# A change to a kernel

A Trainium2 kernel in raw Bass. Each change is traced through the code before it is run; then its result is given, and at the end why.

## The inputs

From the reference program:

~~~python
D_MODEL = 1024
BATCH = 1
SEQ = 1024
DEPTH = 1
CHUNK = 64
Q_BLOCK = 128
HEAD_DIM = 64
DA_HEADS = 4
DA_VDIM = 2 * HEAD_DIM
DA_QK_WIDTH = DA_HEADS * 2 * HEAD_DIM
DA_WIDTH = DA_HEADS * DA_VDIM
SB_HEADS = 8
SB_WIDTH = SB_HEADS * HEAD_DIM
MIX_WIDTH = DA_WIDTH + SB_WIDTH
IN_WIDTH = 2 * DA_QK_WIDTH + DA_WIDTH + 3 * SB_WIDTH
ROPE_THETA = 500000.0
ROPE_DIM = HEAD_DIM // 4
PEER_HEADS = 8
PEER_QDIM = 256
PEER_HALF = PEER_QDIM // 2
N_KEYS = 128
N_EXPERTS = N_KEYS * N_KEYS
PEER_TOPK = 16
PEER_TOKEN_BLOCK = 128
EPS = 1e-6
kernel_name = "hybrid_diffattn_stickbreaking_peer"
_drawn_inputs = setup_inputs
def setup_inputs(seed: int = 0) -> dict:
    key = jax.random.key(seed)
    ks = jax.random.split(key, 12)
    f32 = jnp.float32
    nrm = lambda k, shp, sc: jax.random.normal(k, shp, f32) * sc
    return {
        "x": nrm(ks[0], (BATCH, SEQ, D_MODEL), 1.0),
        "norm1_g": 1.0 + nrm(ks[1], (DEPTH, D_MODEL), 0.02),
        "w_in": nrm(ks[2], (DEPTH, D_MODEL, IN_WIDTH), D_MODEL ** -0.5),
        "da_qk_norm_g": 1.0 + nrm(ks[3], (DEPTH, 2, HEAD_DIM), 0.02),
        "da_lambda": nrm(ks[4], (DEPTH, 4, HEAD_DIM), 0.1),
        "da_subln_g": 1.0 + nrm(ks[5], (DEPTH, DA_VDIM), 0.02),
        "w_out": nrm(ks[6], (DEPTH, MIX_WIDTH, D_MODEL), MIX_WIDTH ** -0.5),
        "norm2_g": 1.0 + nrm(ks[7], (DEPTH, D_MODEL), 0.02),
        "peer_wq": nrm(ks[8], (DEPTH, D_MODEL, PEER_HEADS * PEER_QDIM), D_MODEL ** -0.5),
        "peer_keys": nrm(ks[9], (DEPTH, PEER_HEADS, 2, N_KEYS, PEER_HALF), PEER_HALF ** -0.5),
        "peer_u": nrm(ks[10], (DEPTH, N_EXPERTS, D_MODEL), D_MODEL ** -0.5),
        "peer_v": nrm(ks[11], (DEPTH, N_EXPERTS, D_MODEL), PEER_HEADS ** -0.5),
    }
def setup_inputs(seed=0):
    import zlib
    import numpy as np
    out = dict(_drawn_inputs(seed))
    spreads = {}
    factors = {'da_lambda': 126.824, 'da_subln_g': 2.898, 'norm2_g': 4.259}
    for name, (base, spread) in spreads.items():
        noise = np.random.default_rng([zlib.crc32(name.encode()), seed]).standard_normal(out[name].shape)
        drawn = base * np.exp(spread * noise) if base else spread * noise
        out[name] = __import__('jax').numpy.asarray(drawn.astype(out[name].dtype))
    for name, factor in factors.items():
        out[name] = (out[name] * factor).astype(out[name].dtype)
    return out
~~~

## The kernel

This version passes the check below. Parts that the changes do not touch are left out, as marked.

~~~python
import concourse.bass as bass
from concourse import mybir
from contextlib import ExitStack
F = mybir.dt.float32
R = mybir.dt.float32r
U32 = mybir.dt.uint32
ACT = mybir.ActivationFunctionType
ALU = mybir.AluOpType
AX = mybir.AxisListType
P = 128
T = 1024
D = 1024
C = D // P
TB = T // P
HALF = 512
PEER_HEADS = 8
K = 16
NK = 128
PICKS = PEER_HEADS * K
GB = 2
# ... lines 21 to 23 left out
def project(nc, a_hi, a_lo, ident, cos_d, sin_d, x_d, norm_g_d, w_d, qk_g_d, qT_d, kT_d, v_d):
    G = 6
    ITEMS = 8
    HD = 64
    NH = HALF // HD
    ROT = HD // 4 // 2
    with ExitStack() as c:
        def sb(name, shape, dt=F):
            return c.enter_context(nc.sbuf_tensor(name, shape, dt))
        def sem(name):
            return c.enter_context(nc.semaphore(name))
# ... lines 35 to 87 left out
        def _(sp):
# ... lines 89 to 106 left out
            sp.dma_start(gain[:, :], norm_g_d.unsqueeze(0).to_broadcast([P, D])).then_inc(small_in, 16)
            sp.dma_start(qk_gain[:, :, :], qk_g_d.unsqueeze(0).to_broadcast([P, 2, HD])).then_inc(small_in, 16)
# ... lines 109 to 126 left out
        def _(pool):
            pool.memset(neg_half[:, :], -0.5).then_inc(const_ok, 1)
            pool.wait_ge(const_ok, 1)
            def split_low(g, part):
                s = slice(2 * part, 2 * part + 2)
                pool.wait_ge(w_hi_ok, 4 * g + part + 1)
                pool.tensor_tensor(w_lo[:, g % 2, s], w_raw[:, s], w_hi[:, g % 2, s].bitcast(F),
                                   ALU.subtract).then_inc(w_lo_ok, 1)
# ... lines 135 to 150 left out
        def _(act):
            def split_high(g, part):
# ... lines 153 to 156 left out
                act.activation(w_hi[:, g % 2, s], w_raw[:, s], ACT.Copy).then_inc(w_hi_ok, 1)
            def take_block(tb):
                act.wait_ge(tr_ok, tb + 1)
                act.activation(a_hi[:, :, tb * P:(tb + 1) * P], tr_ps[:, tb % 2], ACT.Copy).then_inc(hi_ok, 1)
# ... lines 161 to 176 left out
            for g in range(G):
                for k in range(ITEMS):
# ... lines 179 to 185 left out
                    else:
                        slot = out_slot(stored)
                        act.wait_ge(pr_ok, n + 1)
                        act.activation(slot, pr_ps[:, n % 4], ACT.Copy,
                                       scale=HD ** -0.5 if g == 3 else 1.0).then_inc(st_ok, 1)
# ... lines 191 to 193 left out
                if g in (1, 2):
                    for pair in range(4):
                        for half in range(2):
                            slot = out_slot(stored)
                            act.wait_ge(qt_ok, 4 * (g - 1) + pair + 1)
                            act.activation(slot, tr_ps[:, pair % 2, 4 * half:4 * half + 4],
                                           ACT.Copy).then_inc(st_ok, 1)
                            stored += 1
        @block.vector
        def _(dve):
            def low(tb):
                dve.wait_ge(hi_ok, tb + 1)
                s = slice(tb * P, (tb + 1) * P)
                dve.tensor_tensor(a_lo[:, :, s], tr_ps[:, tb % 2], a_hi[:, :, s].bitcast(F),
                                  ALU.subtract).then_inc(lo_ok, 1)
# ... lines 209 to 214 left out
            for tb in range(TB + 1):
                if tb < TB:
                    dve.wait_ge(rstd_ok, tb + 1)
                    dve.scalar_tensor_tensor(out=x[:, tb % 4], in0=x[:, tb % 4], scalar=rstd[:, tb:tb + 1],
                                             in1=gain[:, :], op0=ALU.mult, op1=ALU.mult).then_inc(xs_ok, 1)
# ... lines 220 to 224 left out
            for g in range(2):
# ... lines 226 to 231 left out
                dve.tensor_scalar(qk_ss[:, g], qk_ss[:, g], 1.0 / HD, EPS, ALU.mult, ALU.add).then_inc(qvar_ok, 1)
                dve.wait_ge(qrstd_ok, g + 1)
                flat = qk[:, g].rearrange("p b (h d) -> p (b h) d", d=HD)
                dve.tensor_tensor(flat, flat, qk_rstd[:, g].rearrange("p b h -> p (b h)").unsqueeze(2)
                                  .to_broadcast([P, TB * NH, HD]), ALU.mult).then_inc(scaled, 1)
                dve.wait_ge(scaled, g + 1)
                dve.tensor_tensor(flat, flat, qk_gain[:, g].unsqueeze(1).to_broadcast([P, TB * NH, HD]),
                                  ALU.mult).then_inc(gained, 1)
                dve.wait_ge(gained, g + 1)
                for part in range(2):
# ... lines 242 to 253 left out
                    dve.tensor_tensor(t[3], q1, si, ALU.mult).then_inc(rot_mul, 1)
# ... lines 255 to 258 left out
        def _(pe):
# ... lines 260 to 266 left out
            def item(g, k):
# ... lines 268 to 273 left out
                if g in (3, 4):
                    wide = slice((k % 2) * HALF, (k % 2) * HALF + HALF)
# ... lines 276 to 302 left out
def route(nc, a_hi, a_lo, x_first, ident, x_d, w_out_d, norm_g_d, wq_d, keysT_d, h_d, score_d):
# ... lines 304 to 306 left out
    with ExitStack() as c:
        def sb(name, shape, dt=F):
            return c.enter_context(nc.sbuf_tensor(name, shape, dt))
        def sem(name):
            return c.enter_context(nc.semaphore(name))
# ... lines 312 to 325 left out
        sc_ps = c.enter_context(nc.psum_tensor("sc_ps", [P, 2, 4, NK], F))
# ... lines 327 to 352 left out
        def _(sp):
# ... lines 354 to 366 left out
            sp.dma_start(gain[:, :], norm_g_d.unsqueeze(0).to_broadcast([P, D])).then_inc(small_in, 16)
# ... lines 368 to 374 left out
            for n in range(SCORED):
# ... lines 376 to 381 left out
                sp.dma_start(score_d[4 * half:4 * half + 4, :, key * NK:(key + 1) * NK]
# ... lines 383 to 387 left out
        def _(pool):
            pool.memset(neg_half[:, :], -0.5).then_inc(const_ok, 1)
            pool.wait_ge(const_ok, 1)
            def split_low(g):
                for part in range(4):
                    s = slice(2 * part, 2 * part + 2)
                    pool.wait_ge(w_hi_ok, g)
                    pool.tensor_tensor(w_lo[:, g % 2, s], w_raw[:, s], w_hi[:, g % 2, s].bitcast(F),
                                       ALU.subtract).then_inc(w_lo_ok, 1)
            for part in (0, 2):
                s = slice(2 * part, 2 * part + 2)
                pool.wait_ge(first_hi, part + 1)
                pool.tensor_tensor(w_lo[:, 0, s], w_raw[:, s], w_hi[:, 0, s].bitcast(F),
                                   ALU.subtract).then_inc(first_lo[part], 1)
# ... lines 402 to 411 left out
        def _(act):
            def split_high(g):
# ... lines 414 to 416 left out
                act.activation(w_hi[:, g % 2], w_raw[:, :, :], ACT.Copy).then_inc(w_hi_ok, 1)
# ... lines 418 to 423 left out
            def take_block(tb):
                act.wait_ge(tr_ok, tb + 1)
                act.activation(a_hi[:, :, tb * P:(tb + 1) * P], tr_ps[:, :, :], ACT.Copy).then_inc(hi_ok, 1)
            for part in range(4):
                s = slice(2 * part, 2 * part + 2)
                act.wait_ge(first_in[part], 16)
                act.activation(w_hi[:, 0, s], w_raw[:, s], ACT.Copy).then_inc(first_hi, 1)
# ... lines 431 to 438 left out
            for n in range(SCORED):
# ... lines 440 to 442 left out
                act.activation(qT[:, n % 2], pr_ps[:, n % 4], ACT.Copy).then_inc(q_ok, 1)
# ... lines 444 to 446 left out
        def _(dve):
# ... lines 448 to 452 left out
            def mean(tb):
                dve.wait_ge(ss_ok, tb + 1)
                dve.tensor_scalar(ss[:, tb:tb + 1], ss[:, tb:tb + 1], 1.0 / D, EPS, ALU.mult,
                                  ALU.add).then_inc(var_ok, 1)
            def scale(tb):
                dve.wait_ge(rstd_ok, tb + 1)
                dve.scalar_tensor_tensor(out=x_first[:, tb] if tb < GB else xs[:, tb % 2], in0=h[:, tb],
                                         scalar=rstd[:, tb:tb + 1], in1=gain[:, :], op0=ALU.mult,
                                         op1=ALU.mult).then_inc(xs_ok, 1)
            def low(tb):
                dve.wait_ge(hi_ok, tb + 1)
                s = slice(tb * P, (tb + 1) * P)
                dve.tensor_tensor(a_lo[:, :, s], tr_ps[:, :, :], a_hi[:, :, s].bitcast(F),
                                  ALU.subtract).then_inc(lo_ok, 1)
            for part in (1, 3):
                s = slice(2 * part, 2 * part + 2)
                dve.wait_ge(first_hi, part + 1)
                dve.tensor_tensor(w_lo[:, 0, s], w_raw[:, s], w_hi[:, 0, s].bitcast(F),
                                  ALU.subtract).then_inc(first_lo[part], 1)
# ... lines 472 to 475 left out
            for tb in range(TB + 2):
                if tb < TB:
                    add(1, tb)
                if 1 <= tb <= TB:
                    mean(tb - 1)
                    scale(tb - 1)
# ... lines 482 to 489 left out
        def _(pe):
# ... lines 491 to 510 left out
            def query_item(n):
# ... lines 512 to 514 left out
                wide = slice((k % 2) * HALF, (k % 2) * HALF + HALF)
                cols = slice(k // 2 * P, k // 2 * P + P)
                passes = [(w[:, g % 2, ch, cols], a[:, ch, wide]) for ch in range(C)
# ... lines 518 to 546 left out
def hidden(nc, x_hi, x_lo, x_first, iota, iota16, ident, uT_d, u_d, score_d, hid_d, gate_d, pick_v, pick_act,
           blocks=TB):
    H = PEER_HEADS
    SLOTS = 16
    TOK = P // SLOTS
    BATCH = TOK // 2
    STAGE = 64
    PER = STAGE // TOK
# ... lines 555 to 557 left out
    W = TD // 2
    NO_GATES = GB * SLOTS
    LAG = (SLOTS // 2, SLOTS)
    with ExitStack() as c:
        def sb(name, shape, dt=F):
            return c.enter_context(nc.sbuf_tensor(name, shape, dt))
        def sem(name):
            return c.enter_context(nc.semaphore(name))
        u_raw = sb("u_raw", [P, C, P])
        u_hi = sb("u_hi", [P, 2, C, P], R)
# ... lines 568 to 577 stand in the diff
        top_ix = sb("top_ix", [P, H, 2, K], U32)
        top_ixf = sb("top_ixf", [P, H, 2, K])
        best = sb("best", [P, H, K])
        pick = sb("pick", [P, H, K], U32)
        pick_part = sb("pick_part", [P, 2, H, K], U32)
        pick_partf = top.rearrange("p h c k -> p c h k")
        expert = sb("expert", [P, 2, H, K])
        share = sb("share", [P, H, K])
# ... lines 586 to 594 stand in the diff
        found = sb("found", [P, GB, D])
        hid_ps = c.enter_context(nc.psum_tensor("hid_ps", [P, 2, 2, HALF], F))
        gate_ps = c.enter_context(nc.psum_tensor("gate_ps", [P, TOK, NK], F))
        turn_ps = c.enter_context(nc.psum_tensor("turn_ps", [P, 4, P], F))
        score_in = sem("score_in")
        u_in = sem("u_in")
        u_hi_ok = sem("u_hi_ok")
        u_lo_ok = sem("u_lo_ok")
        hid_mm = sem("hid_mm")
# ... lines 604 to 611 stand in the diff
        ranked = sem("ranked")
        looked = sem("looked")
# ... lines 614 to 619 stand in the diff
        late_in = [sem("late_in0"), sem("late_in1")]
        late_dotted = [sem("late_dotted0"), sem("late_dotted1")]
        pick_gelu = sem("pick_gelu")
        block = c.enter_context(nc.Block())
        def late(g):
            return score[:, g * PEER_HEADS:(g + 1) * PEER_HEADS].rearrange("p h n -> p (h n)")
        def late_picks(s):
            return [(g, s * LAG[g] // SLOTS) for g in range(GB) if s * LAG[g] % SLOTS == 0]
        @block.sync
        def _(sp):
            def load_u(j):
                sp.dma_start(u_raw[:, :, :], uT_d[bass.ds(j, 1)].rearrange("o p c i -> p (o c) i"))\
                    .then_inc(u_in, 16)
            def load_scores(tb):
                sp.dma_start(score[:, :, :],
                             score_d[bass.ds(tb, 1)].rearrange("o t (h n) -> t (o h) n", n=NK))\
                    .then_inc(score_in, 16)
            def store_gates(tb, s, n):
                cols = slice(n * NK // PARTS, (n + 1) * NK // PARTS)
                sp.wait_ge(gate_ok, (tb - GB) * SLOTS + s + PER)
                sp.dma_start(gate_d[bass.ds(2 * (tb - GB) + s // PER, 1), :, cols].rearrange("o i j t -> i (o j) t"),
                             stage[:, s // PER, cols]).then_inc(stage_out[s // PER], 16)
            def body(tb, phase, ahead, last):
                for s in range(SLOTS):
                    j = tb * SLOTS + s
                    if not (last and s >= SLOTS - 2):
                        sp.wait_ge(u_lo_ok, j + 2)
                        load_u(j + 2)
                    if phase == 0 and s == 7:
                        sp.wait_ge(looked, LOOKS)
                        load_scores(1)
                    if phase == 1 and s == 0:
                        sp.wait_ge(looked, LOOKS * 2)
                        load_scores(2)
                    if s == 15 and ahead and phase:
                        sp.wait_ge(looked, LOOKS * (tb + 2))
                        load_scores(tb + 2)
                    sp.wait_ge(hid_ok, j + 1)
                    sp.dma_start(hid_d[bass.ds(j, 1)].rearrange("o i t -> i (o t)"),
                                 hid[:, s % 2]).then_inc(hid_out[s % 2], 16)
                    if s % PER < PARTS and s >= PER and phase >= GB:
                        store_gates(tb, 0, s % PER)
                    elif s < PARTS and phase > GB:
                        store_gates(tb - 1, PER, s)
# ... lines 664 to 667 left out
            for tb in range(GB + 1):
                body(tb, tb, True, False)
            with sp.Fori(GB + 1, blocks - 2) as tb:
                body(tb, GB + 1, True, False)
            body(blocks - 2, GB + 1, False, False)
            body(blocks - 1, GB + 1, False, True)
            for n in range(PARTS):
                store_gates(blocks - 1, PER, n)
            for s in range(2):
                sp.wait_ge(hid_out[s], 16 * blocks * SLOTS // 2)
                sp.wait_ge(stage_out[s], 16 * PARTS * (blocks - GB))
        @block.scalar
        def _(act):
            def exponents(tb):
                act.wait_ge(ranked, RANKS * tb + 10)
                act.activation(share[:, :, :], share[:, :, :], ACT.Exp).then_inc(exped, 1)
            def round_u(j, s, first):
                act.wait_ge(u_in, 16 * (j + 1))
# ... lines 686 to 701 stand in the diff
                    if not (last and s == SLOTS - 1):
                        round_u(j + 1, (s + 1) % 2, phase == 0 and s == 0)
                    if phase == 0 and s == 6:
# ... lines 705 to 712 stand in the diff
                    act.activation(hid[:, s % 2].rearrange("p (h n) -> p h n", h=2),
                                   hid_ps[:, s % 2, :, 0:W], ACT.Gelu).then_inc(hid_ok, 1)
                    if phase < GB:
                        continue
                    if phase > GB and s % PER == 0:
                        act.wait_ge(stage_out[s // PER], 16 * PARTS * (tb - GB))
                    act.wait_ge(gate_mm, j - NO_GATES + 1)
                    t0 = (s % PER) * TOK
                    act.activation(stage[:, s // PER, :, t0:t0 + TOK].rearrange("p j t -> p t j"),
                                   gate_ps[:, :, :], ACT.Copy).then_inc(gate_ok, 1)
            round_u(0, 0, True)
            for tb in range(GB + 1):
                body(tb, tb, False)
            with act.Fori(GB + 1, blocks - 1) as tb:
                body(tb, GB + 1, False)
            body(blocks - 1, GB + 1, True)
            for g in range(GB):
                act.wait_ge(dotted[g], PICKS - LAG[g])
                act.wait_ge(late_dotted[g], LAG[g])
            act.activation(pick_act[:, :, :], pick_act[:, :, :], ACT.Gelu).then_inc(pick_gelu, 1)
        @block.gpsimd
        def _(pool):
            def low_u(j, s):
# ... lines 736 to 741 stand in the diff
                    .then_inc(found_in[g], 16)
            def gather_late(g, n):
                if n:
                    pool.wait_ge(late_dotted[g], n)
                else:
                    pool.wait_ge(looked, LOOKS * blocks)
                k = PICKS - LAG[g] + n
                pool.indirect_dma_start(late(g), None, u_d,
                                        bass.IndirectOffsetOnAxis(ap=pick_u[:, g, k:k + 1], axis=0))\
                    .then_inc(late_in[g], 16)
            def body(tb, phase, last):
                for s in range(SLOTS):
# ... lines 754 to 778 stand in the diff
            with pool.Fori(GB + 1, blocks - 1) as tb:
                body(tb, GB + 1, False)
            body(blocks - 1, GB + 1, True)
# ... lines 782 to 802 stand in the diff
            def keys_first_values(tb):
                reached(score_in, 16 * (tb + 1))
                for h, half in streams:
                    last = dve.max(top[:, h, half, 0:8], score[:, 2 * h + half])
                last.then_inc(ranked, 1)
            def keys_first_indices(tb):
                reached(ranked, RANKS * tb + 1)
# ... lines 810 to 828 left out
            def pair_sums(tb):
                reached(ranked, RANKS * tb + 5)
                dve.tensor_copy(top_ixf[:, :, :, :], top_ix[:, :, :, :])
                dve.tensor_tensor(cand[:, :, :, :], top[:, :, 0].unsqueeze(3).to_broadcast([P, H, K, K]),
                                  top[:, :, 1].unsqueeze(2).to_broadcast([P, H, K, K]),
# ... lines 834 to 851 left out
            def pairs_second(tb):
# ... lines 853 to 855 left out
                last.then_inc(tables, 1)
                dve.wait_ge(tables, TABLES * tb + 1)
                dve.tensor_tensor(share[:, :, :], best[:, :, :],
                                  best[:, :, 0:1].to_broadcast([P, H, K]), ALU.subtract).then_inc(ranked, 1)
# ... lines 860 to 869 left out
            def sum_shares(tb):
                dve.wait_ge(exped, tb + 1)
                dve.tensor_reduce(total[:, 0], share[:, :, :], AX.X, ALU.add).then_inc(looked, 1)
                dve.wait_ge(looked, LOOKS * tb + 7)
                dve.reciprocal(total[:, 1], total[:, 0]).then_inc(tables, 1)
                dve.wait_ge(tables, TABLES * tb + 2)
                dve.tensor_tensor(share[:, :, :], share[:, :, :],
                                  total[:, 1].unsqueeze(2).to_broadcast([P, H, K]), ALU.mult).then_inc(looked, 1)
            def look_equal(tb, half):
# ... lines 879 to 882 left out
                dve.tensor_tensor(cand[:, :, :, :], pick_partf[:, half].unsqueeze(3).to_broadcast([P, H, K, K]),
                                  iota16[:, :].unsqueeze(1).unsqueeze(1).to_broadcast([P, H, K, K]),
                                  ALU.is_equal).then_inc(looked, 1)
            def look_times(tb, half):
                dve.wait_ge(looked, LOOKS * tb + 3 * half + 1)
                dve.tensor_tensor(cand[:, :, :, :], cand[:, :, :, :],
                                  top_ixf[:, :, half].unsqueeze(2).to_broadcast([P, H, K, K]),
                                  ALU.mult).then_inc(looked, 1)
# ... lines 891 to 909 stand in the diff
                if s == 1:
                    keys_first_indices(tb)
                if s == 2:
                    keys_take_out(tb)
                if s == 3:
                    keys_second_values(tb)
# ... lines 916 to 940 left out
                    sum_shares(tb)
            def flat(t):
                return t.rearrange("p h k -> p (h k)")
            def keep_picks(g):
                dve.wait_ge(looked, LOOKS * (g + 1))
                dve.scalar_tensor_tensor(out=pick_u[:, g], in0=flat(expert[:, 0]), scalar=float(NK),
# ... lines 947 to 957 stand in the diff
                                         op0=ALU.mult, op1=ALU.mult,
                                         accum_out=pick_act[:, g, bass.ds(n, 1)]).then_inc(dotted[g], 1)
                if not last:
                    dve.wait_ge(dotted[g], n + 1)
                    dve.tensor_copy(pick_now[:, g:g + 1], pick_u[:, g, bass.ds(n + 1, 1)]).then_inc(pick_ok[g], 1)
            def dot_late(g, n):
                k = PICKS - LAG[g] + n
                dve.wait_ge(late_in[g], 16 * (n + 1))
                dve.scalar_tensor_tensor(out=late(g), in0=late(g), scalar=1.0, in1=x_first[:, g],
                                         op0=ALU.mult, op1=ALU.mult,
                                         accum_out=pick_act[:, g, k:k + 1]).then_inc(late_dotted[g], 1)
            def body(tb, phase, last):
# ... lines 970 to 976 stand in the diff
                    else:
                        dot(0, j - 1 - LAG[0], False)
                        if phase > 1 or s:
                            dot(1, j - 1 - LAG[1], False)
                    if last and s:
                        for g, n in late_picks(s - 1):
                            dot_late(g, n)
                    if not last:
                        rank(tb + 1, s)
                if phase == 0:
                    keep_picks(1)
                elif not last:
                    read_tables(tb + 1, phase == 1)
            for s in range(SLOTS):
                rank(0, s)
            keep_picks(0)
            for tb in range(GB + 1):
                body(tb, tb, False)
            with dve.Fori(GB + 1, blocks - 1) as tb:
                body(tb, GB + 1, False)
            body(blocks - 1, GB + 1, True)
            for g in range(GB):
                dot(g, PICKS - LAG[g] - 1, True)
            for g, n in late_picks(SLOTS - 1):
                dot_late(g, n)
            dve.wait_ge(pick_gelu, 1)
            dve.tensor_tensor(pick_act[:, :, :], pick_act[:, :, :], pick_share[:, :, :], ALU.mult)
        @block.tensor
        def _(pe):
            def turn(tb):
                pe.wait_ge(looked, LOOKS * (tb + 1))
                for n, src in enumerate((expert[:, 0], expert[:, 1], share[:, :, :])):
                    last = pe.transpose(turn_ps[:, n], src.rearrange("p h k -> p (h k)"), ident[:, :])
                last.then_inc(turned, 1)
            def body(tb, phase, last):
                for s in range(SLOTS):
                    j = tb * SLOTS + s
                    pe.wait_ge(u_lo_ok, j + 1)
                    if not (phase == 0 and s < 2):
                        pe.wait_ge(hid_ok, j - 1)
                    n = 0
                    for ch in range(C):
                        for w, x in ((u_hi, x_hi), (u_hi, x_lo), (u_lo, x_hi)):
                            for half in range(2):
                                mm = pe.matmul(hid_ps[:, s % 2, half, 0:W], w[:, s % 2, ch],
                                               x[:, ch, GB * P + half * W:GB * P + (half + 1) * W],
                                               start=n == 0, stop=n == 3 * C - 1)
                            n += 1
                    mm.then_inc(hid_mm, 1)
                    if s == 15 and phase and not last:
                        turn(tb + 1)
                    if phase < GB:
# ... lines 1029 to 1041 stand in the diff
            with pe.Fori(GB + 1, blocks - 1) as tb:
                body(tb, GB + 1, False)
            body(blocks - 1, GB + 1, True)
def attend(nc, ident, mask_da_d, mask_sb_d, mix_hi, mix_lo, lam_d, sub_g_d, qT_d, kT_d, v_d):
    HEADS_A = 4
    HEADS_B = 8
    HD = 64
# ... lines 1049 to 1052 left out
    SCALE = HD ** -0.5
    LAMBDA_INIT = 0.8 - 0.6
    PER = 4
# ... lines 1056 to 1062 left out
    with ExitStack() as c:
        def sb(name, shape, dt=F):
            return c.enter_context(nc.sbuf_tensor(name, shape, dt))
        def sem(name):
            return c.enter_context(nc.semaphore(name))
        mask_raw = sb("mask_raw", [P, 2, P])
        mask = sb("mask", [P, 2, P], R)
        unit = sb("unit", [P, P], R)
# ... lines 1071 to 1093 left out
        s_ps = c.enter_context(nc.psum_tensor("s_ps", [P, 2, T], F))
        wT_ps = c.enter_context(nc.psum_tensor("wT_ps", [P, 2, PER, P], F))
        o_ps = c.enter_context(nc.psum_tensor("o_ps", [P, HALF], F))
        oT_ps = c.enter_context(nc.psum_tensor("oT_ps", [P, HALF], F))
# ... lines 1098 to 1148 left out
        def _(sp):
# ... lines 1150 to 1155 left out
            sp.dma_start(lam[:, :, :], lam_d.unsqueeze(0).to_broadcast([P, 4, HD])).then_inc(small_in, 16)
            sp.dma_start(sub_g[:, :], sub_g_d.unsqueeze(0).to_broadcast([P, P])).then_inc(small_in, 16)
# ... lines 1158 to 1166 left out
        def _(pool):
            pool.memset(half_neg[:, :], -0.5).then_inc(setup, 1)
            pool.wait_ge(setup, 1)
            for h in range(HEADS_A):
# ... lines 1171 to 1173 left out
                pool.tensor_tensor(osq[:, :, :], o[:, h % 2], o[:, h % 2], ALU.mult).then_inc(sq_ok, 1)
# ... lines 1175 to 1177 left out
        def _(act):
            def exps(u):
                h, i = units[u]
                for part in range(2):
# ... lines 1182 to 1185 left out
                    act.activation(prob[:, u % 3, part, 0:(i + 1) * P], s_ps[:, m % 2, 0:(i + 1) * P], ACT.Exp,
                                   scale=SCALE, bias=npeak[:, m % 4:m % 4 + 1],
                                   accum_out=zsum[:, u % 4, part:part + 1]).then_inc(p_ok, 1)
            def take_pieces(u):
                h, i = units[u]
                for n, blocks in enumerate(pieces(i)):
# ... lines 1192 to 1195 left out
                    act.activation(wT[:, at % 4, 0:len(blocks)], wT_ps[:, at % 2, 0:len(blocks)],
                                   ACT.Copy).then_inc(wT_ok, 1)
            def mix_high(h, half):
                act.wait_ge(oT_ok, 2 * h + half + 1)
                act.activation(mix_hi[:, h, half * HALF:(half + 1) * HALF], oT_ps[:, :],
                               ACT.Copy).then_inc(hi_ok, 1)
# ... lines 1202 to 1214 left out
            def softplus_part(n):
# ... lines 1216 to 1222 left out
                act.activation(soft[:, n % 2, w], soft[:, n % 2, w], ACT.Exp, scale=-1.0).then_inc(e_ok, 1)
# ... lines 1224 to 1230 left out
            def mix_high_b(k):
# ... lines 1232 to 1234 left out
                act.activation(mix_hi[rows, 4 + h // 2, half * HALF:(half + 1) * HALF], o_half(k)[rows, :],
                               ACT.Copy).then_inc(hib_ok, 1)
# ... lines 1237 to 1244 left out
        def _(dve):
            def peaks(u):
                h, i = units[u]
                for part in range(2):
# ... lines 1249 to 1255 left out
                    dve.tensor_scalar(npeak[:, m % 4:m % 4 + 1], peak[:, m % 4:m % 4 + 1], -SCALE, None,
                                      ALU.mult).then_inc(npeak_ok, 1)
            def combine_parts(u):
# ... lines 1259 to 1265 left out
                dve.scalar_tensor_tensor(out=ratio[:, u % 4:u % 4 + 1], in0=zsum[:, u % 4, 0:1],
                                         scalar=neg_lam[:, 0:1], in1=zinv[:, u % 4, 1:2],
                                         op0=ALU.mult, op1=ALU.mult).then_inc(ratio_ok, 1)
                dve.wait_ge(ratio_ok, u + 1)
                dve.scalar_tensor_tensor(out=prob[:, u % 3, 0, w], in0=prob[:, u % 3, 1, w],
                                         scalar=ratio[:, u % 4:u % 4 + 1], in1=prob[:, u % 3, 0, w],
                                         op0=ALU.mult, op1=ALU.add).then_inc(w_ok, 1)
            def output(u):
# ... lines 1274 to 1277 left out
                dve.tensor_scalar(o[:, h % 2, i], o_ps[:, 0:P], zinv[:, u % 4, 0:1], None,
                                  ALU.mult).then_inc(o_ok, 1)
            def mean_square(h):
# ... lines 1281 to 1285 left out
                dve.tensor_scalar(var[:, 0], var[:, 0], 1.0 / P, EPS, ALU.mult, ALU.add).then_inc(var_ok, 1)
            def normed(h):
                dve.wait_ge(rstd_ok, h + 1)
                dve.tensor_tensor(o[:, h % 2], o[:, h % 2], var[:, 1].unsqueeze(2).to_broadcast([P, TB, P]),
                                  ALU.mult).then_inc(on_ok, 1)
                dve.wait_ge(on_ok, 2 * h + 1)
                dve.tensor_tensor(o[:, h % 2], o[:, h % 2], sub_g[:, :].unsqueeze(1).to_broadcast([P, TB, P]),
                                  ALU.mult).then_inc(on_ok, 1)
            def mix_low(h, half):
                s = slice(half * HALF, (half + 1) * HALF)
                dve.wait_ge(hi_ok, 2 * h + half + 1)
                dve.tensor_tensor(mix_lo[:, h, s], oT_ps[:, :], mix_hi[:, h, s].bitcast(F),
                                  ALU.subtract).then_inc(lo_ok, 1)
# ... lines 1299 to 1303 left out
            dve.tensor_tensor(lam_prod[:, :, :], lam[:, 0:4:2], lam[:, 1:4:2], ALU.mult).then_inc(lam_ok, 1)
# ... lines 1305 to 1307 left out
            dve.tensor_tensor(neg_lam[:, :], lam_exp[:, 1:2], lam_exp[:, 0:1], ALU.subtract).then_inc(lam_ok, 1)
# ... lines 1309 to 1329 left out
            def logs(n):
# ... lines 1331 to 1338 left out
                dve.tensor_tensor_scan(logw[:, n % 2, w][:, ::-1], ones[:, w], soft[:, n % 2, w][:, ::-1],
                                       0.0, ALU.mult, ALU.subtract).then_inc(scan_ok, 1)
# ... lines 1341 to 1343 left out
            def take_pieces_b(n):
                h, i = units_b[n]
                for m, blocks in enumerate(pieces(i)):
# ... lines 1347 to 1352 left out
                    dve.tensor_copy(wT[:, at % 4, 0:len(blocks)],
                                    wT_ps[:, at % 2, 0:len(blocks)]).then_inc(wTb_ok, 1)
            def mix_low_b(k):
# ... lines 1356 to 1359 left out
                dve.tensor_tensor(mix_lo[rows, 4 + h // 2, s], o_half(k)[rows, :],
                                  mix_hi[rows, 4 + h // 2, s].bitcast(F), ALU.subtract).then_inc(lob_ok, 1)
# ... lines 1362 to 1463 left out
def weigh(nc, v_d, hid_d, gate_d, h_d, pick_v, pick_act, out_d):
# ... lines 1465 to 1468 left out
    PICK = PICKS // GROUPS
    PAIRS = GROUPS // 2
    BANKS = 4
    with ExitStack() as c:
        def sb(name, shape, dt=F):
            return c.enter_context(nc.sbuf_tensor(name, shape, dt))
        def sem(name):
            return c.enter_context(nc.semaphore(name))
# ... lines 1477 to 1484 left out
        pick_now = sb("pick_now4", [P, 2, GB, PICK], U32)
# ... lines 1486 to 1497 left out
        pick_ok = sem("pick_ok4")
# ... lines 1499 to 1503 left out
        def _(sp):
# ... lines 1505 to 1521 left out
            for tb in list(range(GB, TB)) + list(range(GB)):
                if tb >= GB:
                    sp.wait_ge(added, DENSE * (GROUPS - 1) + tb - GB + 1)
                else:
                    sp.wait_ge(picked[tb], PICKS)
# ... lines 1527 to 1529 left out
        def _(act):
            def high(p, s, first):
# ... lines 1532 to 1535 left out
                act.activation(v_hi[:, s], v_raw[:, s], ACT.Copy).then_inc(v_hi_ok, 1)
                act.wait_ge(gated, g + 1)
                act.activation(a_hi[:, s], act_in[:, s], ACT.Copy).then_inc(a_hi_ok, 1)
# ... lines 1539 to 1544 left out
        def _(pool):
            def low(p, s):
                g = 2 * p + s
                pool.wait_ge(pick_ok, g + 1)
                pool.wait_ge(v_hi_ok, g + 1)
                pool.tensor_tensor(v_lo[:, s], v_raw[:, s], v_hi[:, s].bitcast(F),
                                   ALU.subtract).then_inc(v_lo_ok, 1)
# ... lines 1552 to 1557 left out
                pool.tensor_tensor(a_lo[:, s], act_in[:, s], a_hi[:, s].bitcast(F),
                                   ALU.subtract).then_inc(a_lo_ok, 1)
# ... lines 1560 to 1563 left out
        def _(dve):
            def gates(p, s):
                dve.wait_ge(a_in[s], 32 * p + 32)
                a = act_in[:, s].rearrange("p j (q t) -> p j q t", t=STAGE)
                dve.tensor_tensor(a, a, gate_in[:, s].rearrange("p q j t -> p j q t"),
                                  ALU.mult).then_inc(gated, 1)
# ... lines 1570 to 1573 left out
            def add_pick(p, s, n, first):
                k = PICK * (2 * p + s) + n
                dve.wait_ge(found_in[s][n], 16 * GB * (p + 1))
                for b in range(GB):
                    if not first:
                        dve.wait_ge(picked[b], k)
                    dve.scalar_tensor_tensor(out=acc[:, b], in0=found[:, s, b, n],
                                             scalar=pick_act[:, b, bass.ds(k, 1)], in1=acc[:, b],
                                             op0=ALU.mult, op1=ALU.add).then_inc(picked[b], 1)
            def hand_out(p, s):
# ... lines 1584 to 1586 left out
                dve.tensor_copy(pick_now[:, s], pick_v[:, :, bass.ds(PICK * (2 * p + s), PICK)])\
                    .then_inc(pick_ok, 1)
            def body(p, first, last):
                for s in range(2):
                    g = 2 * p + s
                    adds(g, 0, 2)
                    if not (last and s == 1):
                        gates(p + s, 1 - s)
                    adds(g, 2, 3)
                    add_pick(p, s, 0, first and s == 0)
                    adds(g, 3, 5)
                    add_pick(p, s, 1, False)
                    adds(g, 5, DENSE)
                    if not last:
                        hand_out(p + 1, s)
# ... lines 1602 to 1643 left out
def layer(nc, x, norm1_g, w_in, qk_norm_g, lam, subln_g, w_out, norm2_g, wq, keysT, uT, u, v, ident_d, iota_d,
          mask_da_d, mask_sb_d, cos_d, sin_d, out):
    def dram(name, shape):
        return nc.dram_tensor(name, shape, F, kind="Internal").ap()
# ... lines 1648 to 1654 left out
    with ExitStack() as outer:
        pick_v = outer.enter_context(nc.sbuf_tensor("pick_v", [P, GB, PICKS], U32))
        pick_act = outer.enter_context(nc.sbuf_tensor("pick_act", [P, GB, PICKS], F))
        with ExitStack() as c:
            def sb(name, shape, dt=F):
                return c.enter_context(nc.sbuf_tensor(name, shape, dt))
# ... lines 1661 to 1663 left out
            iota = sb("iota", [P, NK])
# ... lines 1665 to 1714 left out
~~~

## The check

Each version is built for the chip and then run in the instruction-level simulator with its race detector on. The run must end, and the outputs must be finite and agree with the reference within bounds. A version can fail by a data race, a semaphore race, a deadlock, NaN or inf, wrong values, a read of memory that it has not written, or a refusal by the build. The simulator fills memory that was never written with NaN and refuses most reads of bytes that still belong to an earlier tile.

## Change 1, to the kernel above

~~~diff
--- before.py
+++ after.py
@@ -568,10 +568,8 @@
         u_lo = sb("u_lo", [P, 2, C, P], R)
         hid = sb("hid", [P, 2, TD])
         stage = sb("stage", [P, 2, NK, STAGE])
-        row_hot = sb("row_hot", [P, 2, BATCH, NK], R)
-        col_hot = sb("col_hot", [P, 2, BATCH, NK])
-        col_hi = sb("col_hi", [P, 2, BATCH, NK], R)
-        col_lo = sb("col_lo", [P, 2, BATCH, NK], R)
+        row_hot = sb("row_hot", [P, 2, TOK, NK])
+        col_gate = sb("col_gate", [P, 2, TOK, NK])
         score = sb("score", [P, 2 * H, NK])
         cand = score.rearrange("p (h x) (y b) -> p h (x y) b", x=2, b=K)
         top = sb("top", [P, H, 2, K])
@@ -586,9 +584,9 @@
         total = sb("total", [P, 2, H])
         row_t = sb("row_t", [P, P])
         col_t = sb("col_t", [P, P])
-        g_hi = sb("g_hi", [P, P], R)
-        g_lo = sb("g_lo", [P, P])
+        g_t = sb("g_t", [P, P])
         tick = sb("tick", [P, 1])
+        pulse = sb("pulse", [P, 1])
         pick_u = sb("pick_u", [P, GB, PICKS], U32)
         pick_share = sb("pick_share", [P, GB, PICKS])
         pick_now = sb("pick_now", [P, GB], U32)
@@ -604,8 +602,7 @@
         hid_ok = sem("hid_ok")
         hid_out = [sem("hid_out0"), sem("hid_out1")]
         col_ok = sem("col_ok")
-        col_hi_ok = sem("col_hi_ok")
-        col_lo_ok = sem("col_lo_ok")
+        table_ok = sem("table_ok")
         gate_mm = sem("gate_mm")
         gate_ok = sem("gate_ok")
         stage_out = [sem("stage_out0"), sem("stage_out1")]
@@ -614,6 +611,8 @@
         exped = sem("exped")
         turned = sem("turned")
         tables = sem("tables")
+        kept = sem("kept")
+        pulse_ok = sem("pulse_ok")
         pick_ok = [sem("pick_ok0"), sem("pick_ok1")]
         found_in = [sem("found_in0"), sem("found_in1")]
         dotted = [sem("dotted0"), sem("dotted1")]
@@ -686,16 +685,6 @@
                 if not first:
                     act.wait_ge(hid_mm, j - 1)
                 act.activation(u_hi[:, s], u_raw[:, :, :], ACT.Copy).then_inc(u_hi_ok, 1)
-            def col_high(j, s, first):
-                for b in range(2):
-                    act.wait_ge(col_ok, 2 * j + b + 1)
-                    if not first:
-                        act.wait_ge(gate_mm, j)
-                    for i in range(BATCH):
-                        t = s * TOK + BATCH * b + i
-                        last = act.activation(col_hi[:, b, i], col_hot[:, b, i], ACT.Copy,
-                                              scale=g_hi[:, t:t + 1].bitcast(F))
-                    last.then_inc(col_hi_ok, 1)
             def body(tb, phase, last):
                 for s in range(SLOTS):
                     j = tb * SLOTS + s
@@ -705,8 +694,6 @@
                         exponents(0)
                     if s == (14 if phase == 0 else 12) and not last:
                         exponents(tb + 1)
-                    if phase >= GB:
-                        col_high(j - NO_GATES, s, phase == GB and s == 0)
                     if not (phase == 0 and s < 2):
                         act.wait_ge(hid_out[s % 2], 8 * (j - s % 2))
                     act.wait_ge(hid_mm, j + 1)
@@ -736,6 +723,8 @@
                 pool.wait_ge(u_hi_ok, j + 1)
                 pool.tensor_tensor(u_lo[:, s % 2], u_raw[:, :, :], u_hi[:, s % 2].bitcast(F),
                                    ALU.subtract).then_inc(u_lo_ok, 1)
+            def pause():
+                pool.tensor_tensor(pulse[:, :], pulse[:, :], pulse[:, :], ALU.mult)
             def gather(g):
                 pool.indirect_dma_start(found[:, g], None, u_d,
                                         bass.IndirectOffsetOnAxis(ap=pick_now[:, g:g + 1], axis=0))\
@@ -754,25 +743,16 @@
                     j = tb * SLOTS + s
                     if not (last and s == SLOTS - 1):
                         low_u(j + 1, s + 1)
-                    if phase < GB:
-                        for g in range(GB):
-                            if j >= LAG[g]:
-                                pool.wait_ge(pick_ok[g], j - LAG[g] + 1)
-                                gather(g)
-                    else:
-                        for b in range(2):
-                            t0 = s * TOK + BATCH * b
-                            pool.wait_ge(col_ok, 2 * (j - NO_GATES) + b + 1)
-                            if not (phase == GB and s == 0):
-                                pool.wait_ge(gate_mm, j - NO_GATES)
-                            pool.wait_ge(pick_ok[b], j - LAG[b] + 1)
-                            pool.tensor_tensor(col_lo[:, b], col_hot[:, b],
-                                               g_lo[:, t0:t0 + BATCH].unsqueeze(2).to_broadcast([P, BATCH, NK]),
-                                               ALU.mult).then_inc(col_lo_ok, 1)
-                            gather(b)
+                    for g in range(GB):
+                        if phase >= GB or j >= LAG[g]:
+                            pool.wait_ge(pick_ok[g], j - LAG[g] + 1)
+                            pause()
+                            gather(g)
                     if last:
                         for g, n in late_picks(s):
                             gather_late(g, n)
+            pool.memset(pulse[:, :], 0.0).then_inc(pulse_ok, 1)
+            pool.wait_ge(pulse_ok, 1)
             low_u(0, 0)
             for tb in range(GB + 1):
                 body(tb, tb, False)
@@ -782,21 +762,21 @@
         @block.vector
         def _(dve):
             streams = [(h, half) for h in range(H) for half in range(2)]
-            wide = iota[:, :].unsqueeze(1).to_broadcast([P, BATCH, NK])
-            def one_hots(tb, s, first):
+            def gate_factors(tb, s, early):
                 j = (tb - GB) * SLOTS + s
+                if not (early and s < 2):
+                    dve.wait_ge(gate_mm, j - 1)
                 for b in range(2):
                     t0 = s * TOK + BATCH * b
-                    if not first:
-                        dve.wait_ge(gate_mm, j)
-                        dve.wait_ge(col_lo_ok, 2 * j - 1 + b)
-                        dve.wait_ge(col_hi_ok, 2 * j - 1 + b)
-                    dve.tensor_tensor(row_hot[:, b], wide,
+                    dve.tensor_tensor(row_hot[:, s % 2, BATCH * b:BATCH * (b + 1)],
+                                      iota[:, :].unsqueeze(1).to_broadcast([P, BATCH, NK]),
                                       row_t[:, t0:t0 + BATCH].unsqueeze(2).to_broadcast([P, BATCH, NK]),
                                       ALU.is_equal)
-                    dve.tensor_tensor(col_hot[:, b], wide,
-                                      col_t[:, t0:t0 + BATCH].unsqueeze(2).to_broadcast([P, BATCH, NK]),
-                                      ALU.is_equal).then_inc(col_ok, 1)
+                for i in range(TOK):
+                    t = s * TOK + i
+                    last = dve.tensor_scalar(col_gate[:, s % 2, i], iota[:, :], col_t[:, t:t + 1], g_t[:, t:t + 1],
+                                             ALU.is_equal, ALU.mult)
+                last.then_inc(col_ok, 1)
             def reached(semaphore, value):
                 dve.wait_ge(semaphore, value)
                 dve.memset(tick[:, :], 0.0)
@@ -891,19 +871,15 @@
             def look_sum(tb, half):
                 dve.wait_ge(looked, LOOKS * tb + 3 * half + 2)
                 dve.tensor_reduce(expert[:, half], cand[:, :, :, :], AX.X, ALU.add).then_inc(looked, 1)
-            TABLES = 4
+            TABLES = 2
             def read_tables(tb, first):
                 dve.wait_ge(turned, tb - GB + 1)
                 if not first:
-                    dve.wait_ge(col_hi_ok, 2 * SLOTS * (tb - GB))
-                    dve.wait_ge(col_lo_ok, 2 * SLOTS * (tb - GB))
+                    dve.wait_ge(col_ok, SLOTS * (tb - GB))
                 dve.tensor_copy(row_t[:, :], turn_ps[:, 0])
                 dve.tensor_copy(col_t[:, :], turn_ps[:, 1])
-                dve.tensor_copy(g_hi[:, :], turn_ps[:, 2]).then_inc(tables, 1)
-                dve.wait_ge(tables, TABLES * tb + 3)
-                dve.tensor_tensor(g_lo[:, :], turn_ps[:, 2], g_hi[:, :].bitcast(F),
-                                  ALU.subtract).then_inc(tables, 1)
-                dve.wait_ge(tables, TABLES * tb + 4)
+                dve.tensor_copy(g_t[:, :], turn_ps[:, 2]).then_inc(table_ok, 1)
+                dve.wait_ge(table_ok, tb - GB + 1)
             def rank(tb, s):
                 if s == 0:
                     keys_first_values(tb)
@@ -947,11 +923,9 @@
                                          in1=flat(expert[:, 1]), op0=ALU.mult, op1=ALU.add)
                 dve.scalar_tensor_tensor(out=pick_v[:, g], in0=flat(expert[:, 1]), scalar=float(NK),
                                          in1=flat(expert[:, 0]), op0=ALU.mult, op1=ALU.add)
-                dve.tensor_copy(pick_share[:, g], flat(share[:, :, :])).then_inc(tables, 1)
-                dve.wait_ge(tables, TABLES * g + 3)
+                dve.tensor_copy(pick_share[:, g], flat(share[:, :, :])).then_inc(kept, 1)
+                dve.wait_ge(kept, g + 1)
                 dve.tensor_copy(pick_now[:, g:g + 1], pick_u[:, g, 0:1]).then_inc(pick_ok[g], 1)
-                dve.memset(tick[:, :], 0.0).then_inc(tables, 1)
-                dve.wait_ge(tables, TABLES * g + 4)
             def dot(g, n, last):
                 dve.wait_ge(found_in[g], 16 * (n + 1))
                 dve.scalar_tensor_tensor(out=found[:, g], in0=found[:, g], scalar=1.0, in1=x_first[:, g],
@@ -970,7 +944,7 @@
                 for s in range(SLOTS):
                     j = tb * SLOTS + s
                     if phase >= GB:
-                        one_hots(tb, s, phase == GB and s == 0)
+                        gate_factors(tb, s, phase == GB)
                     if phase == 0:
                         if s % 2 and s > 1:
                             dot(0, s // 2 - 1, False)
@@ -1029,13 +1003,10 @@
                         continue
                     if not (phase == GB and s == 0):
                         pe.wait_ge(gate_ok, j - NO_GATES)
+                    pe.wait_ge(col_ok, j - NO_GATES + 1)
                     for t in range(TOK):
-                        b, i = t // BATCH, t % BATCH
-                        if i == 0:
-                            pe.wait_ge(col_hi_ok, 2 * (j - NO_GATES) + b + 1)
-                            pe.wait_ge(col_lo_ok, 2 * (j - NO_GATES) + b + 1)
-                        pe.matmul(gate_ps[:, t], row_hot[:, b, i], col_hi[:, b, i], start=True, stop=False)
-                        mm = pe.matmul(gate_ps[:, t], row_hot[:, b, i], col_lo[:, b, i], start=False, stop=True)
+                        mm = pe.matmul(gate_ps[:, t], row_hot[:, s % 2, t], col_gate[:, s % 2, t],
+                                       start=True, stop=True)
                     mm.then_inc(gate_mm, 1)
             for tb in range(GB + 1):
                 body(tb, tb, False)
~~~

### Trace

**Step 1. Hunks in order.**
- Buffers: `row_hot` and `col_gate` become [P,2,TOK,NK] F; `col_hot`, `col_hi`, `col_lo` go. `g_t` replaces `g_hi`/`g_lo`; `pulse` [P,1] is new.
- Semaphores: `table_ok`, `kept`, `pulse_ok` arrive; `col_hi_ok`, `col_lo_ok` go.
- Scalar engine: `col_high` and its call go.
- Pool: `pause()` is added; `col_lo` work goes; both gathers now run in one loop; a `pulse` memset with a wait precedes `low_u(0, 0)`.
- Vector: `one_hots` becomes `gate_factors`.
- Vector: `TABLES` goes from 4 to 2; `read_tables` uses `col_ok` and `table_ok`.
- Vector: `keep_picks` uses `kept`; the `tick` memset and its wait go. The call in `body` changes.
- PE: one fp32 matmul per token replaces the hi/lo pair; it waits on `col_ok`.

**Step 2. Space and operand legality.** H=8 and 128/16 give TOK=8, BATCH=4. Old hot buffers: four of 2·4·128·4 = 4096 bytes. New: two of 8192 bytes. The sum is equal, and `g_t` saves 512 bytes against `pulse`'s few. The fp32 matmul has a 128×128 stationary and 128 moving columns, 512 bytes of output, so four tokens share a bank. Each is a one-matmul group with `start=True`; clearing bits does not clear data, as the Trainium skill's PSUM page states, so earlier tokens survive. The tensor_scalar has two [P,1] scalars, both F. Legal.

**Step 3. Values.** For pick row p and token t, `col_gate` is (iota == col_t)·g_t. `row_hot` is the row one-hot. Their product over p sums g at (row, col), as hi plus lo did before. `g_t` is a full fp32 copy of `turn_ps[:, 2]`, and no rounded dtype stands in the new path. The values hold.

**Step 4. Are the factor buffers overwritten too early?** Phase GB, s=0 and 1 skip the wait; they write slots 0 and 1, untouched before. At s=2, j=2, the wait is `gate_mm` ≥ 1, which item 0's last matmul posts. In a middle trip, tb=3, s=0, j=16 waits for 15, item 14, the last user of slot 0. The last trip, tb=7, s=15, j=95 waits for 94, item 93. On the reading side PE waits `col_ok` ≥ j+1; the increment sits on the eighth tensor_scalar, behind the two `row_hot` writes in a strict FIFO. `gate_ok` still guards `gate_ps`. This access closes.

**Step 5. Table counts.** `tables` now gets one from `pairs_second` and one from `sum_shares` per block. For tb=0 the waits are 1 and 2; for tb=1, 3 and 4; for tb=7, 15 and 16. These agree with `TABLES = 2`. Lines 834 to 855 and 860 to 869 are partly unseen, and no verdict rests on them. `kept` reaches 1 then 2, waited at `g + 1`. `table_ok` reaches 1 at tb=2 and 6 at tb=7; the wait asks for tb−1, the same numbers.

**Step 6. Can `read_tables` overwrite tables in use?** For argument tb=3 it waits `col_ok` ≥ 16, all of block 2's factors. `turned` ≥ 2 covers the transposes. The copies of `row_t` and `col_t` precede the `g_t` copy on the same queue, and `table_ok` is waited before the next `gate_factors`. Nothing reads half a table.

**Step 7. Do removed waits leave others exposed?** `u_lo` reuse: `low_u` waits `u_hi_ok`, and `round_u` waited `hid_mm` ≥ j−1 first. `found[:, g]` reuse: the gather waits `pick_ok[g]` ≥ j−LAG+1, raised after `dotted`. For j=32, g=0, that is 25, raised after dot n=23, which DVE runs in slot 32. Pool no longer needs `gate_mm`, and DVE waits for an older item than before, so no new cycle forms. PE item j needs DVE's factors j, which need PE item j−2. There is no deadlock here.

**Step 8. Are accesses of `pulse` ordered?** The line is `pool.tensor_tensor(pulse[:, :], pulse[:, :], pulse[:, :], ALU.mult)`, with no `then_inc`. The memset is closed for the first pause by `pool.wait_ge(pulse_ok, 1)`. Next, a slot with both gathers, j=16. Pool runs: `low_u(17)`; wait `pick_ok[0]` ≥ 9; pause; gather(0); wait `pick_ok[1]` ≥ 1; pause; gather(1). The second pause reads and writes `pulse`, which the first pause writes.

Does the wait between them tell that the first pause is complete? `pick_ok[1]` = 1 was raised by `keep_picks(1)` at the end of DVE's body 0, and depends on no j=16 pause. In the middle trip j=40, `pick_ok[1]` ≥ 25 follows dot(1, 23), whose data came from gather(1) of slot 39. It too says nothing of slot 40's first pause. gather(0)'s `found_in[0]` is not waited by Pool before the second pause. So no semaphore path leads from one pause to the next within a slot.

**Step 9. Does the engine itself order them?** The Trainium skill's GPSIMD page warns that completion does not hold back the next Pool instruction; its stale read is of partitions a different core wrote. Here each core reads its own partitions, so the silicon hazard it names does not clearly arise. That is no completed-before-start order for the detector, though. The printed code treats same-engine dependence as needing a semaphore: Pool's own `const_ok` wait after the `neg_half` memset, the new `pulse_ok` wait, and DVE's waits on `kept`, `scaled` and `gained`. The removed `tick` memset also carried an increment and a wait. Only the pause chain has neither.

**Step 10. Is `tick` now exposed instead?** Its remaining use is in `reached`, each followed by DVE work whose count the next stage waits for, as `ranked` shows. The removed memset takes its own hazard away. Nothing new there.

**Step 11. Forecast.** The factor buffers, tables, counts, space and values hold. The one open place is `pulse`: read-after-write and write-after-write between two pauses of one slot, from j=16 on, with nothing that orders them. It is present on every schedule, if the detector counts same-engine accesses on Pool. That condition is the remaining doubt. A data race on `pulse` is the likelier first result.

Verdict before the run: it fails with a data race (chance of passing: 35 in 100).

### Result

The version failed with a data race.

~~~text
RaceCondition: Single-core race (core 0)
READ(pulse) without proper synchronization with prior op WRITE(pulse) which is Pool instruction #92, but this READ is only synchronized with Pool instructions through #91.
Prior Instruction I-9853 :  PL TensorTensor wait:S[pick_ok0]>=1 out=[dt.float32@pulse_set:[[1, 128], [1, 1]]] in=[dt.float32@pulse_set:[[1, 128], [1, 1]], dt.float32@pulse_set:[[1, 128], [1, 1]]] op=AluOpType.mult 
Current Instruction I-9860 :  PL TensorTensor wait:S[pick_ok0]>=2 out=[dt.float32@pulse_set:[[1, 128], [1, 1]]] in=[dt.float32@pulse_set:[[1, 128], [1, 1]], dt.float32@pulse_set:[[1, 128], [1, 1]]] op=AluOpType.mult 
~~~

## Trying a fix

Step 8 found it: `pulse` in `pause()` has no `then_inc`. The message shows it earlier than j=16: I-9853 waits `pick_ok0` ≥ 1 (j=8), I-9860 waits ≥ 2 (j=9). Each pause must post `pulse_ok` and be waited for; the count must span both gather streams.

~~~diff
--- before.py
+++ after.py
@@ -724,6 +724,7 @@
                 pool.tensor_tensor(u_lo[:, s % 2], u_raw[:, :, :], u_hi[:, s % 2].bitcast(F),
                                    ALU.subtract).then_inc(u_lo_ok, 1)
-            def pause():
-                pool.tensor_tensor(pulse[:, :], pulse[:, :], pulse[:, :], ALU.mult)
+            def pause(count):
+                pool.tensor_tensor(pulse[:, :], pulse[:, :], pulse[:, :], ALU.mult).then_inc(pulse_ok, 1)
+                pool.wait_ge(pulse_ok, count)
             def gather(g):
                 pool.indirect_dma_start(found[:, g], None, u_d,
@@ -747,5 +748,5 @@
                         if phase >= GB or j >= LAG[g]:
                             pool.wait_ge(pick_ok[g], j - LAG[g] + 1)
-                            pause()
+                            pause(2 * j - LAG[0] - LAG[1] + g + 2 if phase else j - LAG[0] + 2)
                             gather(g)
                     if last:
~~~

Every pause now completes before its gather, so the next pause follows it through `pulse_ok`. The memset gives 1; j=8 to 15 wait 2 to 9, j=16 waits 10 and 11, and j=127 ends at 233, equal to 1 + 120 + 112. Each wait follows its own increment on Pool, so it adds no cycle. A wrong count would deadlock or race. The likelier remaining risk is a second race in the new vector work, hidden so far. Chance of passing: 77 in 100.

The patched version passed the check.

The run confirms that the `pulse` chain was the only failure left; the patched version was not run on a chip. The patch cures it with real order, but the wait also holds Pool and its gather until the pause ends. With one `pulse_ok` the count must span both gather streams, but "Each pause must post `pulse_ok`" is too strong: a semaphore for each stream, waited for right after its pause, would do, and without the pause there would be no chain to order.

## Why change 1 failed

The rule, from the message, is that a read on Pool must be synchronized with the prior Pool write of the same bytes; queue order does not count. A gather issued after a pause does not carry that pause's completion, so `dot` and `pick_ok` give no path back to it. The printed Pool code of the first kernel holds no such buffer: `col_lo` had `col_lo_ok` and a wait on `gate_mm`.

On a chip only the checker objects (not run): both instructions cover the same [P, 1] from one start partition, so by the GPSIMD page each core rereads its own partitions. `pulse` is also always 0 times 0, and nothing else reads it.

The trace in hindsight. Step 8 decided it.

Step 11 places the fault "between two pauses of one slot, from j=16 on". The reported pair lies in successive slots, before j=16. The pair within a slot is unordered too, but later.

Step 9 says "Only the pause chain has neither". The printed `dve.memset(tick[:, :], 0.0)` in `reached` has no increment of its own either; where the code is printed, as in `keys_first_values`, a later instruction on the same queue posts `ranked`, and the next `reached` waits for it.

Step 10 rests partly on left-out ranking lines. Step 8 calls j=40 a middle trip, but it lies in tb=2, before Pool's `Fori` over tb=3 to 6; the counts it gives there are right.

The failing run settles the doubt of steps 9 and 11: the detector does count Pool against Pool. The patched version keeps the factor buffers and table counts of steps 2 to 6 as they were and passes, which supports those steps.

To carry over. When an added instruction reads what an earlier instruction on the same engine wrote, its own last run included, look for a semaphore path from the earlier one's completion to the read, or an explicit drain between the two; a path through a DMA that the engine issued after the earlier one, without first waiting for that one or an explicit drain, does not carry that completion.
